# Moving part of the first norm's square sum to ScalarE, and separate completion signals for the mLSTM denominator and numerator products

A Trainium2 kernel in raw Bass, reviewed for correctness before it was run.

## The reference

~~~python
import jax, jax.numpy as jnp
from jax import lax
import numpy as np
D_MODEL = 2048
BATCH = 1
SEQ = 256
DEPTH = 2
N_MIXERS = 2
N_A = (DEPTH + N_MIXERS - 1) // N_MIXERS
N_B = DEPTH // N_MIXERS
EPS = 1e-6
ROPE_THETA = 10000.0
A_HEADS = 16
A_HEAD_DIM = D_MODEL // A_HEADS
A_Q_WIDTH = A_HEADS * A_HEAD_DIM
IDX_HEADS = 16
IDX_DIM = 64
TOPK_MAX = 256
Q_BLOCK = 128
A_OFF_K = A_Q_WIDTH
A_OFF_V = A_OFF_K + A_HEAD_DIM
A_OFF_QI = A_OFF_V + A_HEAD_DIM
A_OFF_KI = A_OFF_QI + IDX_HEADS * IDX_DIM
A_OFF_WI = A_OFF_KI + IDX_DIM
A_IN = A_OFF_WI + IDX_HEADS
B_HEADS = 8
B_V_DIM = D_MODEL // B_HEADS
B_QK_DIM = B_V_DIM // 2
CHUNK = 64
B_OFF_K = B_HEADS * B_QK_DIM
B_OFF_V = 2 * B_HEADS * B_QK_DIM
B_OFF_O = B_OFF_V + B_HEADS * B_V_DIM
B_OFF_G = B_OFF_O + B_HEADS * B_V_DIM
B_IN = B_OFF_G + 2 * B_HEADS
M_INIT = -1e30
D_FF = 5632
CONV_WIDTH = 3
kernel_name = "hybrid_dsa_mlstm_convffn"
def rmsnorm(x, gain):
    xf = x.astype(jnp.float32)
    y = xf * lax.rsqrt(jnp.mean(xf * xf, axis=-1, keepdims=True) + EPS)
    return (y * gain.astype(jnp.float32)).astype(x.dtype)
def rope_tables(seq, dim):
    inv = 1.0 / (ROPE_THETA ** (jnp.arange(0, dim, 2, dtype=jnp.float32) / dim))
    ang = jnp.arange(seq, dtype=jnp.float32)[:, None] * inv[None, :]
    return jnp.cos(ang), jnp.sin(ang)
def apply_rope(x, cos, sin):
    xf = x.astype(jnp.float32)
    half = xf.shape[-1] // 2
    x1, x2 = xf[..., :half], xf[..., half:]
    c = cos[None, :, None, :]
    s = sin[None, :, None, :]
    return jnp.concatenate([x1 * c - x2 * s, x1 * s + x2 * c], axis=-1).astype(x.dtype)
def dsa_mixer(h, w_in, q_gain, k_gain, idx_k_gain, w_out, cos_a, sin_a, cos_i, sin_i):
    bsz, seq, _ = h.shape
    proj = h @ w_in
    q = proj[..., :A_OFF_K].reshape(bsz, seq, A_HEADS, A_HEAD_DIM)
    k = proj[..., A_OFF_K:A_OFF_V].reshape(bsz, seq, 1, A_HEAD_DIM)
    v = proj[..., A_OFF_V:A_OFF_QI]
    qi = proj[..., A_OFF_QI:A_OFF_KI].reshape(bsz, seq, IDX_HEADS, IDX_DIM)
    ki = proj[..., A_OFF_KI:A_OFF_WI].reshape(bsz, seq, 1, IDX_DIM)
    wi = proj[..., A_OFF_WI:].astype(jnp.float32) * (IDX_HEADS ** -0.5 * IDX_DIM ** -0.5)
    q = apply_rope(rmsnorm(q, q_gain), cos_a, sin_a)
    k = apply_rope(rmsnorm(k, k_gain), cos_a, sin_a)[:, :, 0]
    qi = apply_rope(qi, cos_i, sin_i)
    ki = apply_rope(rmsnorm(ki, idx_k_gain), cos_i, sin_i)[:, :, 0]
    n_keep = min(TOPK_MAX, seq // 4)
    qb = min(Q_BLOCK, seq)
    nblk = seq // qb
    key_pos = jnp.arange(seq, dtype=jnp.int32)
    def blocks(t):
        return jnp.swapaxes(t.reshape(bsz, nblk, qb, *t.shape[2:]), 0, 1)
    def attend_block(args):
        q_blk, qi_blk, wi_blk, q_pos = args
        causal = key_pos[None, None, :] <= q_pos[None, :, None]
        rel = jax.nn.relu(jnp.einsum('bqhd,bsd->bqhs', qi_blk, ki))
        score = jnp.einsum('bqhs,bqh->bqs', rel, wi_blk).astype(jnp.float32)
        score = jnp.where(causal, score, -jnp.inf)
        _, sel = lax.top_k(score, n_keep)
        valid = sel <= q_pos[None, :, None]
        k_sel = jax.vmap(lambda kb, ib: kb[ib])(k, sel)
        v_sel = jax.vmap(lambda vb, ib: vb[ib])(v, sel)
        logits = jnp.einsum('bqhd,bqkd->bqhk', q_blk, k_sel).astype(jnp.float32) * (A_HEAD_DIM ** -0.5)
        logits = jnp.where(valid[:, :, None, :], logits, -jnp.inf)
        p = jax.nn.softmax(logits, axis=-1).astype(v.dtype)
        return jnp.einsum('bqhk,bqkd->bqhd', p, v_sel)
    out = lax.map(attend_block, (blocks(q), blocks(qi), blocks(wi), key_pos.reshape(nblk, qb)))
    out = jnp.swapaxes(out, 0, 1).reshape(bsz, seq, A_Q_WIDTH)
    return out @ w_out
def to_chunks(t, nc, cl):
    t = t.reshape(t.shape[0], nc, cl, *t.shape[2:])
    return jnp.swapaxes(jnp.swapaxes(t, 0, 1), 2, 3)
def mlstm_chunkwise(q, k, v, log_i, log_f):
    bsz, seq, nh, dk = q.shape
    dv = v.shape[-1]
    cl = min(CHUNK, seq)
    nc = seq // cl
    tril = jnp.tril(jnp.ones((cl, cl), dtype=bool))
    def step(carry, inp):
        c_mat, n_vec, m = carry
        qj, kj, vj, li, lf = inp
        b = jnp.cumsum(lf, axis=-1)
        a = b + m[..., None]
        dmat = b[..., :, None] - b[..., None, :] + li[..., None, :]
        dmat = jnp.where(tril, dmat, -jnp.inf)
        m_t = jnp.maximum(a, jnp.max(dmat, axis=-1))
        inter = jnp.exp(a - m_t)
        s = jnp.einsum('bhtd,bhsd->bhts', qj, kj) * jnp.exp(dmat - m_t[..., None])
        num = inter[..., None] * jnp.einsum('bhtd,bhdv->bhtv', qj, c_mat) + jnp.einsum('bhts,bhsv->bhtv', s, vj)
        den = inter * jnp.einsum('bhtd,bhd->bht', qj, n_vec) + jnp.sum(s, axis=-1)
        hj = num / jnp.maximum(jnp.abs(den), jnp.exp(-m_t))[..., None]
        b_end = b[..., -1]
        g = b_end[..., None] - b + li
        m_new = jnp.maximum(b_end + m, jnp.max(g, axis=-1))
        decay = jnp.exp(b_end + m - m_new)
        wts = jnp.exp(g - m_new[..., None])
        c_new = decay[..., None, None] * c_mat + jnp.einsum('bhs,bhsd,bhsv->bhdv', wts, kj, vj)
        n_new = decay[..., None] * n_vec + jnp.einsum('bhs,bhsd->bhd', wts, kj)
        return (c_new, n_new, m_new), hj
    init = (jnp.zeros((bsz, nh, dk, dv), jnp.float32),
            jnp.zeros((bsz, nh, dk), jnp.float32),
            jnp.full((bsz, nh), M_INIT, jnp.float32))
    xs = (to_chunks(q, nc, cl), to_chunks(k, nc, cl), to_chunks(v, nc, cl),
          to_chunks(log_i, nc, cl), to_chunks(log_f, nc, cl))
    _, hs = lax.scan(step, init, xs)
    hs = jnp.swapaxes(jnp.swapaxes(hs, 2, 3), 0, 1)
    return hs.reshape(bsz, seq, nh, dv)
def mlstm_mixer(h, w_in, gate_bias, head_gain, w_out):
    bsz, seq, _ = h.shape
    proj = h @ w_in
    f32 = jnp.float32
    q = proj[..., :B_OFF_K].reshape(bsz, seq, B_HEADS, B_QK_DIM).astype(f32)
    k = proj[..., B_OFF_K:B_OFF_V].reshape(bsz, seq, B_HEADS, B_QK_DIM).astype(f32) * (B_QK_DIM ** -0.5)
    v = proj[..., B_OFF_V:B_OFF_O].reshape(bsz, seq, B_HEADS, B_V_DIM).astype(f32)
    o = jax.nn.sigmoid(proj[..., B_OFF_O:B_OFF_G].astype(f32))
    gates = proj[..., B_OFF_G:].astype(f32) + gate_bias.astype(f32)
    log_i = gates[..., :B_HEADS]
    log_f = jax.nn.log_sigmoid(gates[..., B_HEADS:])
    h_tilde = mlstm_chunkwise(q, k, v, log_i, log_f)
    h_norm = rmsnorm(h_tilde, head_gain.reshape(B_HEADS, B_V_DIM))
    h_out = (h_norm.reshape(bsz, seq, B_HEADS * B_V_DIM) * o).astype(h.dtype)
    return h_out @ w_out
def conv_ffn(h, w_up, conv_w, conv_b, w_down):
    up = h @ w_up
    gate, val = up[..., :D_FF], up[..., D_FF:]
    gate = lax.conv_general_dilated(
        gate, conv_w[:, None, :].astype(gate.dtype), window_strides=(1,),
        padding=[(CONV_WIDTH - 1, 0)], dimension_numbers=('NWC', 'WIO', 'NWC'),
        feature_group_count=D_FF) + conv_b
    return (jax.nn.gelu(gate, approximate=False) * val) @ w_down
def setup_inputs(seed: int = 0) -> dict:
    key = jax.random.key(seed)
    ks = jax.random.split(key, 20)
    def nrm(k, shape, scale):
        return jax.random.normal(k, shape, jnp.float32) * scale
    x = nrm(ks[0], (BATCH, SEQ, D_MODEL), 1.0)
    a_norm = 1.0 + nrm(ks[1], (N_A, D_MODEL), 0.02)
    a_w_in = nrm(ks[2], (N_A, D_MODEL, A_IN), D_MODEL ** -0.5)
    a_q_gain = 1.0 + nrm(ks[3], (N_A, A_HEAD_DIM), 0.02)
    a_k_gain = 1.0 + nrm(ks[4], (N_A, A_HEAD_DIM), 0.02)
    a_idx_k_gain = 1.0 + nrm(ks[5], (N_A, IDX_DIM), 0.02)
    a_w_out = nrm(ks[6], (N_A, A_Q_WIDTH, D_MODEL), A_Q_WIDTH ** -0.5)
    b_norm = 1.0 + nrm(ks[7], (N_B, D_MODEL), 0.02)
    b_w_in = nrm(ks[8], (N_B, D_MODEL, B_IN), D_MODEL ** -0.5)
    b_gate_bias = jnp.concatenate([nrm(ks[9], (N_B, B_HEADS), 0.1),
                                   3.0 + nrm(ks[10], (N_B, B_HEADS), 0.1)], axis=-1)
    b_head_norm = 1.0 + nrm(ks[11], (N_B, B_HEADS * B_V_DIM), 0.02)
    b_w_out = nrm(ks[12], (N_B, B_HEADS * B_V_DIM, D_MODEL), (B_HEADS * B_V_DIM) ** -0.5)
    f_norm = 1.0 + nrm(ks[13], (DEPTH, D_MODEL), 0.02)
    f_w_up = nrm(ks[14], (DEPTH, D_MODEL, 2 * D_FF), D_MODEL ** -0.5)
    f_conv_w = nrm(ks[15], (DEPTH, CONV_WIDTH, D_FF), CONV_WIDTH ** -0.5)
    f_conv_b = nrm(ks[16], (DEPTH, D_FF), 0.02)
    f_w_down = nrm(ks[17], (DEPTH, D_FF, D_MODEL), D_FF ** -0.5)
    return {"x": x, "a_norm": a_norm, "a_w_in": a_w_in, "a_q_gain": a_q_gain,
            "a_k_gain": a_k_gain, "a_idx_k_gain": a_idx_k_gain, "a_w_out": a_w_out,
            "b_norm": b_norm, "b_w_in": b_w_in, "b_gate_bias": b_gate_bias,
            "b_head_norm": b_head_norm, "b_w_out": b_w_out,
            "f_norm": f_norm, "f_w_up": f_w_up, "f_conv_w": f_conv_w,
            "f_conv_b": f_conv_b, "f_w_down": f_w_down}
def reference(x, a_norm, a_w_in, a_q_gain, a_k_gain, a_idx_k_gain, a_w_out,
              b_norm, b_w_in, b_gate_bias, b_head_norm, b_w_out,
              f_norm, f_w_up, f_conv_w, f_conv_b, f_w_down):
    seq = x.shape[1]
    cos_a, sin_a = rope_tables(seq, A_HEAD_DIM)
    cos_i, sin_i = rope_tables(seq, IDX_DIM)
    h = x
    for i in range(DEPTH):
        j = i // N_MIXERS
        if i % N_MIXERS == 0:
            h = h + dsa_mixer(rmsnorm(h, a_norm[j]), a_w_in[j], a_q_gain[j], a_k_gain[j],
                              a_idx_k_gain[j], a_w_out[j], cos_a, sin_a, cos_i, sin_i)
        else:
            h = h + mlstm_mixer(rmsnorm(h, b_norm[j]), b_w_in[j], b_gate_bias[j],
                                b_head_norm[j], b_w_out[j])
        h = h + conv_ffn(rmsnorm(h, f_norm[i]), f_w_up[i], f_conv_w[i], f_conv_b[i], f_w_down[i])
    return h
_drawn_inputs = setup_inputs
def setup_inputs(seed=0):
    import zlib
    import numpy as np
    out = dict(_drawn_inputs(seed))
    spreads = {}
    factors = {'a_q_gain': 8.0, 'a_k_gain': 8.0, 'b_norm': 2.98, 'b_head_norm': 6.492, 'f_conv_b': 3.277}
    for name, (base, spread) in spreads.items():
        noise = np.random.default_rng([zlib.crc32(name.encode()), seed]).standard_normal(out[name].shape)
        drawn = base * np.exp(spread * noise) if base else spread * noise
        out[name] = __import__('jax').numpy.asarray(drawn.astype(out[name].dtype))
    for name, factor in factors.items():
        out[name] = (out[name] * factor).astype(out[name].dtype)
    return out
~~~

## The kernel before

This version passed the check below.

Parts that the change does not touch are left out, as marked.

~~~python
from contextlib import ExitStack
import concourse.bass as bass
from concourse import mybir
ALU = mybir.AluOpType
ACT = mybir.ActivationFunctionType
F32 = mybir.dt.float32
F32R = mybir.dt.float32r
AX_X = mybir.AxisListType.X
P = 128
D = 2048
T = 256
KT = D // P
NT = D // P
EPS = 1e-6
FF = 5632
HALF = FF // P // 2
QRT = HALF // 2
A_HEADS = 16
IDX_HEADS = 16
IDX_SCALE = IDX_HEADS ** -0.5 * 64 ** -0.5
N_KEEP = 64
B_HEADS = 8
LAYERS = 2
A_N = 4 + IDX_HEADS // 2 + A_HEADS
N_QI = IDX_HEADS // 2
U_KI, U_WI, U_QI = 0, 1, 2
U_K, U_V, U_Q = U_QI + N_QI, U_QI + N_QI + 1, U_QI + N_QI + 2
KEYS = (U_KI, U_K)
UP_N = 2 * HALF
DN_N = 2 * NT
B_N = 1 + 6 * B_HEADS
FFN_N = 2 * (UP_N + DN_N)
U_A = 0
U_OA = U_A + A_N
U_F0 = U_OA + NT
U_B = U_F0 + FFN_N
U_OB = U_B + B_N
U_F1 = U_OB + NT
U_F = [U_F0, U_F1]
X_A = 0
X_OA = X_A + KT
X_F0 = X_OA + A_HEADS
X_B = X_F0 + NT + 2 * HALF
X_OB = X_B + NT
X_F1 = X_OB + NT
X_F = [X_F0, X_F1]
C_F0 = A_N
C_B = C_F0 + 2 * UP_N
C_F1 = C_B + B_N
C_F = [C_F0, C_F1]
PIECES = [(0, 4, 1), (4, 8, 1), (8, 12, 1), (12, 16, 1)]
OUT_TILES = [(0, 4), (4, 8), (8, 12), (12, 15), (15, 16)]
PIECES_DN = [(0, 4, 1), (4, 8, 1), (8, QRT, 2)]
TURNS = [(0, 0), (0, 1), (1, 0), (1, 1), (0, 2), (1, 2), (0, 3), (1, 3)]
IN_TURNS = {(U + n, p): U * 4 + at + 1 for U in (U_OA, U_OB) for at, (n, p) in enumerate(TURNS)}
def multiplied(U, p=3):
    return IN_TURNS.get((U, p), U * 4 + p + 1) if isinstance(U, int) else U * 4 + (p + 1)
MASKED = -3.0e38
PICKED = -3.39e38
PICKED_TEST = -3.38e38
NEG = -1e30
ROT, LOG, TRN, VAL = 4, 5, 6, 7
class Index:
    def __init__(self, turn, mult, add):
        self.turn, self.mult, self.add = turn, mult, add
    def __add__(self, n):
        return Index(self.turn, self.mult, self.add + n)
    def __sub__(self, n):
        return Index(self.turn, self.mult, self.add - n)
    def __mul__(self, n):
        return Index(self.turn, self.mult * n, self.add * n)
    def __floordiv__(self, n):
        assert self.mult % n == 0
        return Index(self.turn, self.mult // n, self.add // n)
    __radd__, __rmul__ = __add__, __mul__
    def value(self):
        scaled = self.turn * self.mult if self.mult > 1 else self.turn
        return scaled + self.add if self.add else scaled
def num(n):
    return n if isinstance(n, int) else n.value()
# ... lines 81 to 123 left out
def build(nc, xT, a_units, a_out, b_units, b_out, f_up, f_down, consts, tables, cols, norms, conv,
          gate_bias, out):
    with ExitStack() as ctx:
        def sb(name, shape, dt=F32):
            return ctx.enter_context(nc.sbuf_tensor(name, shape, dt))
        def sem(name):
            return ctx.enter_context(nc.semaphore(name))
        hT = sb("hT", [P, NT, T])
        xs = sb("xs", [P, KT, 2, T], F32R)
        mid = sb("mid", [P, HALF, 2, T], F32R)
# ... lines 134 to 139 left out
        cnv = sb("cnv", [P, LAYERS, 2 * HALF, 4])
        gbias = sb("gbias", [64, 1])
        cross = sb("cross", [P, 2, T])
        rB = sb("rB", [P, T])
        acc = sb("acc", [P, T])
        sqp = sb("sqp", [P, T])
        y = sb("y", [P, 2, T])
        ysq = sb("ysq", [P, 2, T])
        qT = sb("qT", [P, 2, T])
        kb = sb("kb", [P, 2, T])
        vT = sb("vT", [P, 2, T])
        hn = sb("hn", [P, 2, T])
        big = sb("big", [P, 2, 3 * P])
        sm = sb("sm", [P, 2, 8, 2])
        scr = sb("scr", [P, 24 * T])
        ident, ones = (con[:, n * P:(n + 1) * P] for n in range(2))
        def scratch(first, size):
            return scr[:, first * T:first * T + size]
        trig = scratch(0, 4 * T).rearrange("p (n t) -> p n t", n=4)
        tab = scratch(4, 6 * T).rearrange("p (n t) -> p n t", n=6)
        CQ, SQ, CK, SK, CKI, SKI = (tab[:, n, :] for n in range(6))
        kT = scratch(10, T)
        kiT = scratch(11, T)
        vN = scratch(12, T).rearrange("p (s d) -> p s d", s=2)
        rp = scratch(13, 2 * T).rearrange("p (n t) -> p n t", n=2)
        score = scratch(15, 3 * P)
        mbias = scr[:, 15 * T + 3 * P:18 * T]
        lg = scratch(18, 3 * P)
        pT = scr[:, 18 * T + 3 * P:21 * T]
        pp = scratch(21, 6 * P).rearrange("p (n t) -> p n t", n=2)
        QBLK = ((0, P), (P, 3 * P))
        wiN = sb("wiN", [P, 2, IDX_HEADS])
        mx8 = sb("mx8", [P, 2, 8])
        mbb = scratch(0, 16 * T).rearrange("p (h n t) -> p h n t", h=B_HEADS, n=2)
        vN2 = scratch(16, 2 * T).rearrange("p (s v) -> p s v", s=2)
        so = scratch(18, 2 * T).rearrange("p (n t) -> p n t", n=2)
        mrow = scr[0:B_HEADS, 20 * T:22 * T]
        bt = scratch(22, 2 * T).rearrange("p (n t) -> p n t", n=2)
        aN = sb("aN", [P, 2, B_HEADS])
        fg = scratch(0, T + 2)
        fc = scratch(2, T)
        fgl = scratch(3, T)
        fv = scratch(4, 2 * T).rearrange("p (n t) -> p n t", n=2)
        mstore = nc.dram_tensor("mstore", (B_HEADS, 2 * T), F32, kind="Internal").ap()
        bank = ctx.enter_context(nc.psum_tensor("bank", [P, 8, 2 * T], F32))
        s_raw = [sem(f"raw_loaded{n}") for n in range(4)]
        s_nrm = sem("norm_gains_loaded")
        s_con = sem("constants_loaded")
        s_tab = sem("tables_loaded")
        s_late = sem("conv_and_bias_loaded")
        s_h0 = [sem(f"x_and_unit0_loaded{n}") for n in range(4)]
        s_hi = sem("weight_hi_ready")
        s_lo = sem("weight_lo_ready")
        s_mm = sem("pieces_multiplied")
        s_cross = sem("cross_copied")
        s_evac = sem("bank_read")
        s_xhi = sem("x_hi_ready")
        s_x = sem("x_ready")
        s_h = sem("h_tile_ready")
        s_acc = sem("squares_summed")
        s_zero = sem("scores_zeroed")
        s_nsum = sem("norm_sum_ready")
        s_nx = sem("norm_mean_ready")
        s_nr = sem("norm_guess_ready")
        s_act = sem("act_steps")
        s_dve = sem("dve_steps")
        s_pool = sem("pool_steps")
        s_clear = sem("pool_cleared")
        s_fc = sem("conv_ready")
        s_fgl = sem("gelu_ready")
        s_fh = sem("gelu_value_ready")
        s_y = sem("projection_ready")
        s_vy = sem("v_wi_ready")
        s_sq = sem("projection_squared")
        s_rot = sem("projection_rotated")
        s_ss = sem("projection_square_sum")
        s_kx = sem("key_mean_ready")
        s_kr = sem("key_guess_ready")
        s_kT = sem("key_ready")
# ... lines 219 to 233 left out
        s_o = sem("attention_out")
        s_gd = sem("gates_dve")
        s_ga = sem("gates_act")
        s_gt = sem("gates_transposed")
        s_bst = sem("m_stored")
        s_bc0 = sem("m_broadcast_first_head")
        s_bc = sem("m_broadcast_other_heads")
        s_bq = sem("mlstm_q_ready")
        s_bk = sem("mlstm_k_ready")
        s_bv = sem("mlstm_v_ready")
        s_bvt = sem("mlstm_v_transposed")
        s_bvn = sem("mlstm_v_natural")
        s_bo = sem("mlstm_o_ready")
        s_boe = sem("mlstm_o_sigmoid")
        s_bS = sem("mlstm_products")
        s_bE = sem("mlstm_decay")
        s_bEm = sem("mlstm_decay_causal")
        s_bP = sem("mlstm_weights")
        s_bnum = sem("mlstm_num_den")
        s_bh = sem("mlstm_h")
        s_bsq = sem("mlstm_h_squared")
        s_bsa = sem("mlstm_squares_added")
        s_bss = sem("mlstm_square_sum")
        s_bx = sem("mlstm_mean")
        s_br = sem("mlstm_guess")
        s_by = sem("mlstm_out")
        s_out = sem("output_stored")
        block = ctx.enter_context(nc.Block())
        @block.sync
        def _(sp):
            def load(src, U, k, width=KT * P):
                if not early(U, 4):
                    sp.wait_ge(s_lo, num((U - 3) * 4))
                sp.dma_start(raw[:, k % 4, 0:width], src).then_inc(s_raw[k % 4], 16)
            sp.dma_start(nrm[:], norms).then_inc(s_nrm, 16)
            for p, (a, z, _) in enumerate(PIECES):
                sp.dma_start(hT[:, a:z, :],
                             xT[a * P:z * P, :].rearrange("(k p) t -> p k t", p=P)).then_inc(s_h0[p], 16)
                sp.dma_start(raw[:, 0, a * P:z * P], a_units[0][:, a * P:z * P]).then_inc(s_h0[p], 16)
# ... lines 273 to 289 left out
            for layer in range(LAYERS):
                for half in range(2):
                    U = U_F[layer] + half * (UP_N + DN_N)
# ... lines 293 to 297 left out
            for n, (a, z) in enumerate(OUT_TILES):
                sp.wait_ge(s_h, 3 * NT + z)
                sp.dma_start(out[a * P:z * P, :].rearrange("(k p) t -> p k t", p=P),
                             hT[:, a:z, :]).then_inc(s_out, 16)
            sp.wait_ge(s_out, 16 * len(OUT_TILES))
        @block.gpsimd
        def _(pool):
            c = Count(pool, s_pool)
            def clear():
                c.step(nc.gpsimd.memset(acc[:], 0.0))
                c.wait()
            def add_square(n):
                c.step(nc.gpsimd.tensor_tensor(sqp[:], tile(hT, n), tile(hT, n), ALU.mult))
                c.wait()
                c.step(nc.gpsimd.tensor_tensor(acc[:], acc[:], sqp[:], ALU.add))
                c.wait()
            def sum_squares(norm):
                pool.wait_ge(s_nsum, num(norm))
                clear()
                def one(n, k):
                    pool.wait_ge(s_h, num((norm - 1) * NT + 1 + n))
                    add_square(n)
                loop(pool, 0, NT, 4, one, c, 8)
                c.step(nc.gpsimd.tensor_copy(sqp[:, 0:1], acc[:, 0:1]))
                c.wait()
                nc.gpsimd.tensor_copy(sqp[:, 1:2], acc[:, 1:2]).then_inc(s_acc, 1)
            four, square = scratch(19, 4 * T), scratch(15, 4 * T)
            for p, (a, z, _) in enumerate(PIECES):
                pool.wait_ge(s_h0[p], 32)
                x4 = hT[:, a:z, :].rearrange("p n t -> p (n t)")
                if p > 1:
                    c.wait()
                c.step(nc.gpsimd.tensor_tensor(square if p else four, x4, x4, ALU.mult))
                if p:
                    c.wait()
                    c.step(nc.gpsimd.tensor_tensor(four, four, square, ALU.add))
            c.wait()
            c.step(nc.gpsimd.tensor_tensor(four[:, 0:2 * T], four[:, 0:2 * T], four[:, 2 * T:4 * T], ALU.add))
            c.wait()
            nc.gpsimd.tensor_tensor(acc[:], four[:, 0:T], four[:, T:2 * T], ALU.add).then_inc(s_acc, 1)
            nc.gpsimd.memset(score, 0.0).then_inc(s_zero, 1)
            def rotate(n, k, width, cos, sin, dst, free=None):
                pool.wait_ge(s_y, num(n + 1))
                src = y[:, k % 2, :]
                step(nc.gpsimd.tensor_tensor(rp[:, 0, :], src, cos, ALU.mult))
                half = width // 2
                for a in range(0, P, half):
                    z = a ^ half
                    step(nc.gpsimd.tensor_tensor(rp[z:z + half, 1, :], src[a:a + half], sin[a:a + half], ALU.mult))
                if free:
                    pool.wait_ge(*free)
                nc.gpsimd.tensor_tensor(dst, rp[:, 0, :], rp[:, 1, :], ALU.add).then_inc(s_rot, 1)
                pool.wait_ge(s_rot, num(n + 1))
            def step(ins):
                c.step(ins)
                c.wait()
            pool.wait_ge(s_zero, 1)
            rotate(0, 0, 64, CKI, SKI, kiT)
            for t in range(N_QI):
# ... lines 357 to 359 left out
            def rotate_query(h, k):
                free = (s_isc, 2 * (N_QI - 1 + h)) if early(h, 2) else (s_log, num(h - 1))
                rotate(h + (N_QI + 2), k, P, CQ, SQ, qT[:, k % 2, :], free)
            pool.wait_ge(s_icomb, num(IDX_HEADS // 2))
            for d in (0, 2):
                blk = score[:, d * P:(d + 1) * P]
                nc.gpsimd.affine_select(out=blk, in_=blk, compare_op=ALU.is_ge, fill=MASKED, base=0,
                                        pattern=[[-1, P]], channel_multiplier=1).then_inc(s_caus, 1)
            step(nc.gpsimd.memset(lg, 0.0))
            for d in (0, 2):
                blk = lg[:, d * P:(d + 1) * P]
                nc.gpsimd.affine_select(out=blk, in_=blk, compare_op=ALU.is_ge, fill=1.0, base=0,
                                        pattern=[[-1, P]], channel_multiplier=1).then_inc(s_mask, 1)
            pool.wait_ge(s_mask, 2)
            for h in (0, 1):
                rotate_query(h, h)
            loop(pool, 2, A_HEADS, 2, rotate_query, c, 6)
            sum_squares(1)
            pool.wait_ge(s_h, num(NT))
            nc.gpsimd.memset(fg[:, 0:2], 0.0).then_inc(s_clear, 1)
            sum_squares(2)
            def add_head_squares(g):
                pool.wait_ge(s_bsq, g + 1)
                if g:
                    pool.wait_ge(s_bss, g)
                nc.gpsimd.tensor_tensor(sqp[:], ysq[:, 0, :], ysq[:, 1, :], ALU.add).then_inc(s_bsa, 1)
            for h in range(B_HEADS):
                if h:
                    add_head_squares(h - 1)
                pool.wait_ge(s_bE, h + 1)
                for d in (0, 2):
                    blk = big[:, h % 2, d * P:(d + 1) * P]
                    nc.gpsimd.affine_select(out=blk, in_=blk, compare_op=ALU.is_ge, fill=0.0, base=0,
                                            pattern=[[1, P]], channel_multiplier=-1).then_inc(s_bEm, 1)
            add_head_squares(B_HEADS - 1)
            pool.wait_ge(s_bss, B_HEADS)
            sum_squares(3)
            nc.gpsimd.memset(fg[:, 0:2], 0.0).then_inc(s_clear, 1)
        @block.scalar
        def _(act):
            c = Count(act, s_act)
            def split(U, k, pieces=PIECES):
                if early(U, 1):
                    act.wait_ge(s_nrm, 16)
# ... lines 404 to 419 left out
            def x_hi(n, norm, sem, value):
                act.wait_ge(sem, num(value))
                nc.scalar.activation(part(xs, n, 0), tile(hT, n), ACT.Copy,
                                     scale=scalar(nrm[:, norm, :], n)).then_inc(s_xhi, 1)
            def guess(dst, tmp, src, done):
# ... lines 425 to 440 left out
            def a_step(i, k):
# ... lines 442 to 445 left out
                for n, U in enumerate(KEYS):
                    late = 1 - n
                    if i == U + 2 + late:
                        act.wait_ge(s_y, num((1, N_QI + 2)[n]))
                        nc.scalar.activation(ysq[:, n, :], y[:, n, :], ACT.Square).then_inc(s_sq, 1)
                    if i == U + 4 + late:
                        act.wait_ge(s_kx, num(n + 1))
# ... lines 453 to 473 left out
                if exists(h - 5, A_HEADS):
                    act.wait_ge(s_o, num(h - 4))
                    nc.scalar.activation(part(mid, h - 5, 0), bank[:, VAL, 0:T], ACT.Copy).then_inc(s_xhi, 1)
                if exists(h - 4, A_HEADS):
                    act.wait_ge(s_pt, num(h - 3))
# ... lines 479 to 481 left out
                if exists(h, A_HEADS):
                    act.wait_ge(s_y, num(h + 11))
                    nc.scalar.activation(ysq[:, j % 2, :], y[:, j % 2, :], ACT.Square).then_inc(s_sq, 1)
                if exists(h - 1, A_HEADS):
                    act.wait_ge(s_ms, num(h))
# ... lines 487 to 513 left out
            def b_step(i, k):
# ... lines 515 to 543 left out
                if r == 1 and exists(g, B_HEADS):
                    act.wait_ge(s_bh, num(g + 1))
                    nc.scalar.activation(ysq[:], hn[:], ACT.Square).then_inc(s_bsq, 1)
                if r == 2 and exists(g, B_HEADS):
                    act.wait_ge(s_bx, num(g + 1))
# ... lines 549 to 564 left out
                if r == 5 and exists(h, B_HEADS):
                    natural(h, 0)
            def natural(h, m):
                act.wait_ge(s_bvt, num(h * 2 + (m + 1)))
                nc.scalar.activation(vN2[:, :, m * P:(m + 1) * P],
                                     bank[:, (TRN, VAL)[m], 0:T].rearrange("p (s v) -> p s v", s=2),
                                     ACT.Copy).then_inc(s_bvn, 1)
            def sigmoid_o(h):
                act.wait_ge(s_bo, num(h * 2 + 2))
                c.step(nc.scalar.activation(so[:], so[:], ACT.Exp, scale=-1.0))
                c.wait()
                c.step(nc.scalar.activation(so[:], so[:], ACT.Ln, bias=1.0))
                c.wait()
                nc.scalar.activation(so[:], so[:], ACT.Exp, scale=-1.0).then_inc(s_boe, 1)
            vT_tmp = kb[:, 0, :]
            act.preload_act_table_set("natural_log_exp_and_others")
            for i in range(20):
                split(i, i)
                a_step(i, i)
            def a_turn(i, k):
                split(U_A + i, U_A + k)
                a_step(i, k)
            loop(act, 20, A_N, 4, a_turn, c, 4)
            def run_out(layer, U0, N_before, tail):
                def turn(i, k):
                    split(U0 + i, U0 + k)
                    out_step(i, k, layer)
                for i in range(4):
                    split(U0 + i, U0 + i)
                    tail(i)
                    out_step(i, i, layer)
                loop(act, 4, NT, 4, turn)
            def a_tail(i):
                for s in ((A_N,), range(A_N + 1, A_N + 7))[i] if i < 2 else ():
                    a_step(s, s)
            def b_tail(i):
                for s in ((B_N,), range(B_N + 1, B_N + 5))[i] if i < 2 else ():
# ... lines 602 to 644 left out
        def _(dve):
            c = Count(dve, s_dve)
            V = nc.vector
            def split(U, k, pieces=PIECES):
                for p, (a, z, inc) in enumerate(pieces):
                    if early(U, 1):
# ... lines 651 to 658 left out
            def evac(U, k, C, k2, dst, done=None, factor=1.0):
                dve.wait_ge(s_cross, num(C + 1))
                V.tensor_tensor(dst, bank[:, k % 4, 0:T], cross[:, k2 % 2, :], ALU.add).then_inc(s_evac, 1)
                dve.wait_ge(s_evac, num(U + 1))
                ins = V.scalar_tensor_tensor(dst, dst, factor, rB[:], ALU.mult, ALU.mult)
# ... lines 664 to 667 left out
            def x_lo(n, norm, X):
                dve.wait_ge(s_xhi, num(X + 1 + n))
                V.scalar_tensor_tensor(part(xs, n, 1), tile(hT, n), scalar(nrm[:, norm, :], n),
                                       part(xs, n, 0).bitcast(F32), ALU.mult, ALU.subtract).then_inc(s_x, 1)
            def exact(x, r, tmp, dst, done=None, factor=1.0):
                step(V.tensor_tensor(tmp, r, r, ALU.mult))
                step(V.tensor_tensor(tmp, tmp, x, ALU.mult))
                step(V.tensor_scalar(tmp, tmp, -0.5 * factor, 1.5 * factor, ALU.mult, ALU.add))
                ins = V.tensor_tensor(dst, r, tmp, ALU.mult)
                if done is None:
# ... lines 678 to 680 left out
            def mean(dst, src, n, done, extra=EPS):
                V.tensor_scalar(dst, src, 1.0 / n, extra, ALU.mult, ALU.add).then_inc(done, 1)
            def norm_factor(norm):
                dve.wait_ge(s_nsum, num(norm + 1))
# ... lines 685 to 733 left out
            def a_step(i, k):
# ... lines 735 to 794 left out
                if exists(h - 5, A_HEADS):
                    dve.wait_ge(s_xhi, num(X_OA + (h - 4)))
                    V.tensor_tensor(part(mid, h - 5, 1), bank[:, VAL, 0:T], part(mid, h - 5, 0).bitcast(F32),
                                    ALU.subtract).then_inc(s_x, 1)
            def add_h(n, U_last, k, units, done):
                dve.wait_ge(s_mm, num(multiplied(U_last)))
                step(V.tensor_tensor(tile(hT, n), tile(hT, n), bank[:, k % 4, 0:T], ALU.add))
                V.tensor_tensor(tile(hT, n), tile(hT, n), bank[:, k % 4, T:2 * T],
                                ALU.add).then_inc(s_evac, units)
                dve.wait_ge(s_evac, num(U_last + 1))
                if done:
                    dve.sem_inc(s_h, 1)
            def out_step(i, k, layer):
                U0 = (U_OA, U_OB)[layer]
                if exists(i - 2, NT):
                    add_h(i - 2, U0 + i - 2, U0 + k - 2, 1, True)
                if exists(i - 3, NT):
                    x_lo(i - 3, 2 * layer + 1, X_F[layer])
            def up_step(i, k, layer, half):
# ... lines 814 to 816 left out
                if k % 2 == 0:
# ... lines 818 to 823 left out
                    if exists(f, HALF):
                        taps = [scalar(cnv[:, layer, :, m], f + half * HALF) for m in range(4)]
                        evac(U0 + i - 2, U0 + k - 2, C0 + i - 2, C0 + k - 2, fg[:, 2:T + 2])
                        step(V.tensor_scalar(fc[:], fg[:, 0:T], taps[0], taps[3], ALU.mult, ALU.add))
                        step(V.scalar_tensor_tensor(fc[:], fg[:, 1:T + 1], taps[1], fc[:], ALU.mult, ALU.add))
                        V.scalar_tensor_tensor(fc[:], fg[:, 2:T + 2], taps[2], fc[:], ALU.mult,
                                               ALU.add).then_inc(s_fc, 1)
                else:
                    f = (i - 3) // 2
# ... lines 833 to 847 left out
            def gates():
                G = B_HEADS
                evac(U_B, U_B, C_B, C_B, y[:, 0, :])
                li, xf, ax, l1 = hn[0:G, 0, :], hn[0:G, 1, :], ysq[0:G, 0, :], big[0:G, 0, 0:T]
                lf, B, a, M = ysq[0:G, 1, :], kb[0:G, 0, :], kb[0:G, 1, :], mrow[:, 0:T]
                step(V.tensor_scalar(li, y[0:G, 0, :], gbias[0:G, :], None, ALU.add))
                step(V.tensor_scalar(xf, y[32:32 + G, 0, :], gbias[32:32 + G, :], None, ALU.add))
                V.scalar_tensor_tensor(ax, xf, -1.0, xf, ALU.mult, ALU.max).then_inc(s_gd, 1)
                step(V.memset(vT[0:G, 1, :], 1.0))
                dve.wait_ge(s_ga, 1)
                step(V.tensor_scalar(lf, xf, 0.0, None, ALU.min))
                step(V.tensor_tensor(lf, lf, l1, ALU.subtract))
                step(V.tensor_tensor_scan(B, vT[0:G, 1, :], lf, 0.0, ALU.mult, ALU.add))
                V.tensor_tensor(a, li, B, ALU.subtract).then_inc(s_gd, 1)
                dve.wait_ge(s_gd, 2)
                step(V.tensor_tensor_scan(M, a, a, MASKED, ALU.max, ALU.max))
                V.tensor_tensor(hn[0:G, 1, :], B, M, ALU.add).then_inc(s_gd, 1)
            def b_evac(i, k, dst, done, factor=1.0):
                evac(U_B + i - 2, U_B + k - 2, C_B + i - 2, C_B + k - 2, dst, done, factor)
            def b_step(i, k):
                if i == 2:
                    gates()
                r = (k - 1) % 6
                h, j = (i - 1) // 6, (k - 1) // 6
                g, l = h - 1, j - 1
                if r == 2 and exists(h, B_HEADS):
                    b_evac(i, k, qT[:, j % 2, :], s_bq)
                if r == 3 and exists(h, B_HEADS):
                    if early(h, 1):
                        dve.wait_ge(s_gt, 1)
                    b_evac(i, k, kb[:, 1, :], s_bk, P ** -0.5)
                if r == 4 and exists(h, B_HEADS):
                    b_evac(i, k, vT[:, 0, :], s_bv)
                if r == 5 and exists(h, B_HEADS):
                    b_evac(i, k, vT[:, 1, :], s_bv)
                    dve.wait_ge(s_bS, num(h + 1))
                    dve.wait_ge(s_bEm, num(h * 2 + 2))
                    V.tensor_tensor(big[:, j % 2, :], bank[:, LOG, 0:3 * P], big[:, j % 2, :],
                                    ALU.mult).then_inc(s_bP, 1)
                if r == 1 and exists(g, B_HEADS):
                    dve.wait_ge(s_bnum, num(g + 1))
                    step(V.tensor_tensor(bt[:, 0, :], bank[:, ROT, 0:T], part(mbb, g, 1), ALU.max))
                    step(V.scalar_tensor_tensor(bt[:, 0, :], bank[:, ROT, 0:T], -1.0, bt[:, 0, :], ALU.mult, ALU.max))
                    step(V.reciprocal(bt[:, 1, :], bt[:, 0, :]))
                    for m in range(2):
                        ins = V.tensor_tensor(hn[:, m, :], bank[:, VAL, m * T:(m + 1) * T], bt[:, 1, :], ALU.mult)
                        if m == 0:
                            c.step(ins)
                    ins.then_inc(s_bh, 1)
                if r in (0, 1) and exists(g, B_HEADS):
                    b_evac(i, k, so[:, r, :], s_bo)
                if r == 2 and exists(g, B_HEADS):
                    dve.wait_ge(s_bss, num(g + 1))
                    mean(bt[:, 0, :], bank[:, ROT, T:2 * T], 2 * P, s_bx)
                if r == 3 and exists(g, B_HEADS):
                    dve.wait_ge(s_br, num(g + 1))
                    exact(bt[:, 0, :], big[:, l % 2, 0:T], bt[:, 1, :], kb_free)
                    dve.wait_ge(s_boe, num(g + 1))
                    for m in range(2):
                        step(V.scalar_tensor_tensor(hn[:, m, :], hn[:, m, :], scalar(nrm[:, 4, :], g * 2 + m),
                                                    kb_free, ALU.mult, ALU.mult))
                        V.tensor_tensor(y[:, m, :], hn[:, m, :], so[:, m, :], ALU.mult).then_inc(s_by, 1)
                if r == 4 and exists(g, B_HEADS):
# ... lines 911 to 990 left out
        def _(pe):
            mm = nc.tensor.matmul
            def unit(U, k, x, X, first=0, bank_of=None, begin=True, end=True, pieces=PIECES,
                     aside={}, only=range(4)):
                b = (k if bank_of is None else bank_of) % 4
# ... lines 996 to 1011 left out
            def norm_sum(norm):
                if norm == 0:
                    pe.wait_ge(s_con, 16)
                pe.wait_ge(s_acc, num(norm + 1))
                mm(bank[:, VAL, 0:T], ones, acc[:], start=True, stop=True).then_inc(s_nsum, 1)
            def a_stage(i, k):
                if i == 1:
                    norm_sum(0)
                for n, U in enumerate(KEYS):
                    if i == U + 2 - n:
                        pe.wait_ge(s_sq, num(n + 1))
                        if n:
                            pe.wait_ge(s_kx, 1)
                        mm(bank[:, ROT, T:2 * T], ones, ysq[:, n, :], start=True, stop=True).then_inc(s_ss, 1)
                for n, U in enumerate((U_WI, U_V)):
                    if i == U + 1:
# ... lines 1028 to 1034 left out
                if isinstance(i, int) and 0 <= i - U_QI - 2 < N_QI:
# ... lines 1036 to 1041 left out
                    for m in range(2):
                        rows = slice(64 * m, 64 * m + 64)
                        for q, (a, z) in enumerate(QBLK):
                            ins = mm(bank[:, LOG + m, a:z], qT[rows, t % 2, q * P:(q + 1) * P], kiT[rows, 0:z - a],
                                     start=True, stop=True)
                        ins.then_inc(s_isc, 1)
                h, j = i - 13, k - 13
# ... lines 1049 to 1058 left out
                if exists(h - 4, A_HEADS):
# ... lines 1060 to 1062 left out
                    else:
                        pe.wait_ge(s_x, num(X_OA + (h - 4)))
                    mm(bank[:, VAL, 0:T], vN[:, 0, :], pT[:, 0:T], start=True, stop=False)
                    mm(bank[:, VAL, P:T], vN[:, 1, :], pT[:, T:3 * P], start=False, stop=True).then_inc(s_o, 1)
                if exists(h - 1, A_HEADS):
                    pe.wait_ge(s_rot, num(h + (N_QI + 2)))
# ... lines 1069 to 1073 left out
                    for q, (a, z) in enumerate(QBLK):
                        ins = mm(bank[:, logits_bank(h - 1), a:z], qT[:, (j - 1) % 2, q * P:(q + 1) * P], kT[:, 0:z - a],
                                 start=True, stop=True)
                    ins.then_inc(s_log, 1)
                if exists(h, A_HEADS):
# ... lines 1079 to 1083 left out
                    for q in range(2):
                        ins = mm(bank[:, ROT, T + q:T + q + 1], ysq[:, j % 2, q * P:(q + 1) * P], ones[:, 0:1],
                                 start=True, stop=True)
                    ins.then_inc(s_ss, 1)
            def b_stage(i, k):
# ... lines 1089 to 1099 left out
                if r == 2 and exists(h, B_HEADS):
                    pe.wait_ge(s_bk, num(h + 1))
                    if not early(h, 1):
                        pe.wait_ge(s_bP, num(h))
                    mm(bank[:, LOG, 0:T], kb[:, 1, 0:P], qT[:, j % 2, :], start=True, stop=True)
                    mm(bank[:, LOG, T:3 * P], kb[:, 1, P:T], qT[:, j % 2, P:T], start=True, stop=True).then_inc(s_bS, 1)
                if r in (3, 4) and exists(h, B_HEADS):
                    m = r - 3
                    pe.wait_ge(s_bv, num(h * 2 + (m + 1)))
                    if early(h, 1):
                        pe.wait_ge(*((s_ga, 3), (s_nx, 3))[m])
                    elif m == 0:
                        pe.wait_ge(s_bvn, num(h * 2 - 1))
                    else:
                        pe.wait_ge(s_bh, num(h))
                    for s in range(2):
                        ins = nc.tensor.transpose(bank[:, (TRN, VAL)[m], s * P:(s + 1) * P],
                                                  vT[:, m, s * P:(s + 1) * P], ident)
                    ins.then_inc(s_bvt, 1)
                if r == 5 and exists(h, B_HEADS):
                    pe.wait_ge(s_bvn, num(h * 2 + 2))
                    pe.wait_ge(s_bP, num(h + 1))
                    if not early(h, 1):
                        pe.wait_ge(s_bx, num(h))
                    wt = big[:, j % 2, :]
                    for m in range(2):
                        v = slice(m * P, (m + 1) * P)
                        mm(bank[:, VAL, m * T:(m + 1) * T], vN2[:, 0, v], wt[:, 0:T], start=True, stop=False)
                        mm(bank[:, VAL, m * T + P:(m + 1) * T], vN2[:, 1, v], wt[:, T:3 * P], start=False, stop=True)
                    mm(bank[:, ROT, 0:T], ones, wt[:, 0:T], start=True, stop=False)
                    mm(bank[:, ROT, P:T], ones, wt[:, T:3 * P], start=False, stop=True).then_inc(s_bnum, 1)
                if r == 0 and exists(g, B_HEADS):
                    pe.wait_ge(s_bsa, num(g + 1))
                    mm(bank[:, ROT, T:2 * T], ones, sqp[:], start=True, stop=True).then_inc(s_bss, 1)
            unit(0, 0, xs, X_A)
            for i in range(1, 20):
                unit(i, i, xs, X_A, aside={0: lambda: a_stage(i - 1, i - 1)})
            def a_turn(i, k):
                unit(U_A + i, U_A + k, xs, X_A, aside={0: lambda: a_stage(i - 1, k - 1)})
            loop(pe, 20, A_N, 4, a_turn)
            def run_out(U0, X0, stage, stages):
                for at, (n, p) in enumerate(TURNS):
                    unit(U0 + n, U0 + n, mid, X0, only=(p,))
                    if at in stages:
                        stage(stages[at], stages[at])
                for n in range(2, 4):
                    unit(U0 + n, U0 + n, mid, X0)
                loop(pe, 4, NT, 4, lambda i, k: unit(U0 + i, U0 + k, mid, X0))
            def run_ffn(layer):
                for half in range(2):
# ... lines 1150 to 1157 left out
                    def down(i, k):
                        if k % 2 == 0:
                            unit(U1 + i, U1 + k, mid, X1, 0, U1 + k, True, False, PIECES_DN)
                        else:
                            unit(U1 + i, U1 + k, mid, X1, QRT, U1 + k - 1, False, True, PIECES_DN)
                    loop(pe, 0, DN_N, 4, down)
            run_out(U_OA, X_OA, a_stage, {at: A_N - 1 + at for at in range(6)})
# ... lines 1165 to 1173 left out
A_DVE = 32
UP_DVE = 8
B_DVE = 20
def kernel(**inputs):
# ... lines 1178 to 1186 left out
    a_cols = np.concatenate([span(ki, wi), span(ki, wi), np.tile(span(wi, wi + IDX_HEADS), 8),
                             span(qi, ki), span(k, qi), span(q, k)])
    i0 = 6144
    gate_rows = np.concatenate([np.tile(span(i0, i0 + 8), 4), np.tile(span(i0 + 8, i0 + 16), 4)])
# ... lines 1191 to 1203 left out
    eye = np.eye(P, dtype=np.float32)
    ones = np.ones((P, P), np.float32)
    tables = []
    for dim in (P, 64):
# ... lines 1208 to 1210 left out
        tables += [np.tile(np.concatenate([cos, cos]), (P // dim, 1)),
                   np.tile(np.concatenate([sin, -sin]), (P // dim, 1))]
    x = arrays["x"]
    ins = {
# ... lines 1215 to 1220 left out
        "f_down": np.stack([down_units(w) for w in arrays["f_w_down"]]),
        "consts": np.concatenate([eye, ones], axis=1),
        "tables": np.concatenate(tables, axis=1),
        "cols": np.stack([arrays["a_q_gain"][0], arrays["a_k_gain"][0], np.tile(arrays["a_idx_k_gain"][0], 2)],
# ... lines 1225 to 1233 left out
    for name, a in ins.items():
        ins[name] = a = np.ascontiguousarray(a)
        args.append(nc.dram_tensor(name, a.shape, mybir.dt.from_np(a.dtype), kind="ExternalInput").ap())
    args.append(nc.dram_tensor("outT", (D, T), F32, kind="ExternalOutput").ap())
# ... lines 1238 to 1241 left out
~~~

## The change

The first RMS norm's square sum is on the start-up path, so the squares of the last four input tiles are taken on ScalarE straight after it splits unit 0, and GpSimd only adds them in. They go into scratch space that the keys and values do not need yet. In the mLSTM head loop, PE now issues the denominator products first under their own semaphore. VectorE can then do the max, abs and reciprocal chain while PE still multiplies the numerator.

~~~diff
--- before.py
+++ after.py
@@ -154,8 +154,9 @@
         scr = sb("scr", [P, 24 * T])
         ident, ones = (con[:, n * P:(n + 1) * P] for n in range(2))
         def scratch(first, size):
             return scr[:, first * T:first * T + size]
+        last_square = scratch(10, 4 * T)
         trig = scratch(0, 4 * T).rearrange("p (n t) -> p n t", n=4)
         tab = scratch(4, 6 * T).rearrange("p (n t) -> p n t", n=6)
         CQ, SQ, CK, SK, CKI, SKI = (tab[:, n, :] for n in range(6))
         kT = scratch(10, T)
@@ -196,8 +197,9 @@
         s_xhi = sem("x_hi_ready")
         s_x = sem("x_ready")
         s_h = sem("h_tile_ready")
         s_acc = sem("squares_summed")
+        s_sq4 = sem("last_tiles_squared")
         s_zero = sem("scores_zeroed")
         s_nsum = sem("norm_sum_ready")
         s_nx = sem("norm_mean_ready")
         s_nr = sem("norm_guess_ready")
@@ -248,9 +250,10 @@
         s_bS = sem("mlstm_products")
         s_bE = sem("mlstm_decay")
         s_bEm = sem("mlstm_decay_causal")
         s_bP = sem("mlstm_weights")
-        s_bnum = sem("mlstm_num_den")
+        s_bden = sem("mlstm_den")
+        s_bnum = sem("mlstm_num")
         s_bh = sem("mlstm_h")
         s_bsq = sem("mlstm_h_squared")
         s_bsa = sem("mlstm_squares_added")
         s_bss = sem("mlstm_square_sum")
@@ -321,17 +324,21 @@
                 c.step(nc.gpsimd.tensor_copy(sqp[:, 0:1], acc[:, 0:1]))
                 c.wait()
                 nc.gpsimd.tensor_copy(sqp[:, 1:2], acc[:, 1:2]).then_inc(s_acc, 1)
             four, square = scratch(19, 4 * T), scratch(15, 4 * T)
+            last = len(PIECES) - 1
             for p, (a, z, _) in enumerate(PIECES):
                 pool.wait_ge(s_h0[p], 32)
                 x4 = hT[:, a:z, :].rearrange("p n t -> p (n t)")
                 if p > 1:
                     c.wait()
-                c.step(nc.gpsimd.tensor_tensor(square if p else four, x4, x4, ALU.mult))
+                if p == last:
+                    pool.wait_ge(s_sq4, 1)
+                else:
+                    c.step(nc.gpsimd.tensor_tensor(square if p else four, x4, x4, ALU.mult))
                 if p:
                     c.wait()
-                    c.step(nc.gpsimd.tensor_tensor(four, four, square, ALU.add))
+                    c.step(nc.gpsimd.tensor_tensor(four, four, last_square if p == last else square, ALU.add))
             c.wait()
             c.step(nc.gpsimd.tensor_tensor(four[:, 0:2 * T], four[:, 0:2 * T], four[:, 2 * T:4 * T], ALU.add))
             c.wait()
             nc.gpsimd.tensor_tensor(acc[:], four[:, 0:T], four[:, T:2 * T], ALU.add).then_inc(s_acc, 1)
@@ -579,8 +586,12 @@
             vT_tmp = kb[:, 0, :]
             act.preload_act_table_set("natural_log_exp_and_others")
             for i in range(20):
                 split(i, i)
+                if i == 0:
+                    a, z, _ = PIECES[-1]
+                    nc.scalar.activation(last_square, hT[:, a:z, :].rearrange("p n t -> p (n t)"),
+                                         ACT.Square).then_inc(s_sq4, 1)
                 a_step(i, i)
             def a_turn(i, k):
                 split(U_A + i, U_A + k)
                 a_step(i, k)
@@ -884,12 +895,13 @@
                     dve.wait_ge(s_bEm, num(h * 2 + 2))
                     V.tensor_tensor(big[:, j % 2, :], bank[:, LOG, 0:3 * P], big[:, j % 2, :],
                                     ALU.mult).then_inc(s_bP, 1)
                 if r == 1 and exists(g, B_HEADS):
-                    dve.wait_ge(s_bnum, num(g + 1))
+                    dve.wait_ge(s_bden, num(g + 1))
                     step(V.tensor_tensor(bt[:, 0, :], bank[:, ROT, 0:T], part(mbb, g, 1), ALU.max))
                     step(V.scalar_tensor_tensor(bt[:, 0, :], bank[:, ROT, 0:T], -1.0, bt[:, 0, :], ALU.mult, ALU.max))
                     step(V.reciprocal(bt[:, 1, :], bt[:, 0, :]))
+                    dve.wait_ge(s_bnum, num(g + 1))
                     for m in range(2):
                         ins = V.tensor_tensor(hn[:, m, :], bank[:, VAL, m * T:(m + 1) * T], bt[:, 1, :], ALU.mult)
                         if m == 0:
                             c.step(ins)
@@ -1121,14 +1133,16 @@
                     pe.wait_ge(s_bP, num(h + 1))
                     if not early(h, 1):
                         pe.wait_ge(s_bx, num(h))
                     wt = big[:, j % 2, :]
+                    mm(bank[:, ROT, 0:T], ones, wt[:, 0:T], start=True, stop=False)
+                    mm(bank[:, ROT, P:T], ones, wt[:, T:3 * P], start=False, stop=True).then_inc(s_bden, 1)
                     for m in range(2):
                         v = slice(m * P, (m + 1) * P)
                         mm(bank[:, VAL, m * T:(m + 1) * T], vN2[:, 0, v], wt[:, 0:T], start=True, stop=False)
-                        mm(bank[:, VAL, m * T + P:(m + 1) * T], vN2[:, 1, v], wt[:, T:3 * P], start=False, stop=True)
-                    mm(bank[:, ROT, 0:T], ones, wt[:, 0:T], start=True, stop=False)
-                    mm(bank[:, ROT, P:T], ones, wt[:, T:3 * P], start=False, stop=True).then_inc(s_bnum, 1)
+                        ins = mm(bank[:, VAL, m * T + P:(m + 1) * T], vN2[:, 1, v], wt[:, T:3 * P],
+                                 start=False, stop=True)
+                    ins.then_inc(s_bnum, 1)
                 if r == 0 and exists(g, B_HEADS):
                     pe.wait_ge(s_bsa, num(g + 1))
                     mm(bank[:, ROT, T:2 * T], ones, sqp[:], start=True, stop=True).then_inc(s_bss, 1)
             unit(0, 0, xs, X_A)
~~~

## The check

The check is the build for the chip, then a run in the instruction-level simulator with its race detector on. The run must end, and the outputs must be finite and agree with the reference within bounds. The ways it can end:

A. it passes
B. a data race: two accesses to the same memory (SBUF, PSUM or DRAM) that nothing orders, a PSUM bank conflict among them
C. a semaphore race: a wait that different increments can meet, or an increment or clear that is not ordered with a wait and can change what the wait sees
D. deadlock or hang: instructions wait on each other for ever, whether the build finds the cycle, the simulator stops, or the run times out
E. NaN or inf turns up in an output or on the way
F. wrong values: finite, but they differ from the reference by more than the check allows
G. a read of memory that was never written or still holds another tile's data, or an access out of bounds
H. the build refuses the kernel: no space, an operand or instruction that the hardware rules do not allow, or a check of the builder such as low-precision accumulation
I. the chip stops the program with an error

## The review, before the run

**1. `last_square = scratch(10, 4 * T)`, the riskiest buffer.** It covers scratch tiles 10 to 13, which are also `kT` (10), `kiT` (11), `vN` (12) and the first half of `rp` (13).
- It is clear of its early neighbours. `trig` is 0–3, `tab` is 4–9, `square` is 15–18 and `four` is 19–22.
- ScalarE writes it once with `.then_inc(s_sq4, 1)`. GpSimd reads it once after `pool.wait_ge(s_sq4, 1)`. One increment meets one wait.
- The first overwrite by GpSimd is `rp` in `rotate(0, 0, ...)`. The `c.wait()` after the PIECES loop has already retired the add that reads `last_square`.
- `kT` and `vN` come from evacuated projections, and `evac` multiplies by `rB`. That needs `s_nsum`, hence `s_acc`, which the final GpSimd add raises after the read. Any engine that writes them is therefore behind the read.
- `mbb` covers the same bytes, but only from layer B on.

**2. `hT` read by ScalarE.** The new activation follows `split(0, 0)`, whose body is partly hidden. That split must read `raw[:, 0]` for all four pieces. Each `s_h0[p]` carries two DMAs of 16, so the safe wait is 32, and 32 also covers `hT[:, 12:16, :]`. The first write to `hT` after loading is `add_h`, far behind `s_acc`. This hidden wait deserves the least trust.

**3. GpSimd counts.**
- p=0 takes one step, p=1 and p=2 take two each, and p=3 now takes one instead of two.
- `Count` tracks the smaller total, and no visible wait by another engine uses `s_pool`.
- At p=3 the same count is waited for twice, which is harmless.
- `four` is read only after the p=2 add has retired.
- No cycle is visible: ScalarE's unit 0 work needs only loads, and GpSimd then waits on ScalarE.

**4. Numerics and table set.** `ACT.Square` is already used under the preloaded set. The operand is 1024 contiguous fp32 values per partition. A last-bit difference in a per-token norm factor should not disturb the selection, because a common positive query scale does not change its order and keys are normalised again.

**5. `s_bden` and `s_bnum`.** Per head, PE waits for `s_bvn`, `s_bP` and, after head 0, `s_bx`. It then writes ROT twice, raises `s_bden`, writes VAL four times and raises `s_bnum`. Each semaphore rises once per head, to 8. VectorE waits for `g + 1` on each, so values match over all heads.
- The reciprocal chain reads only `bank[:, ROT, 0:T]`, `mbb` and `bt`. The two VAL reads stay behind `dve.wait_ge(s_bnum, num(g + 1))`.
- While VectorE reads ROT, PE writes VAL, a different bank. The Trainium skill's PSUM page makes a collision a matter of the same bank and quadrant, so this overlap is allowed.
- PE's next ROT write is the r == 0 square sum. It waits for `s_bsa`, which follows `s_bsq` and `s_bh`, hence VectorE's ROT reads. The next head's ROT write also waits for `s_bx`.
- `s_bnum` now sits on the last matmul of the stage. A wait that used it to mean "PE has finished with `wt` and `vN2`" still holds. The TensorE page says matmuls complete in program order, so it covers all six.
- `ins` leaves the loop as the m = 1 second matmul, the right one to carry the increment.

**6. Written-bits.** ROT opens with `start=True` on 0:T and accumulates on P:T. Its other half, T:2T, holds a finished sum whose data is not cleared and which `s_bx` shows was read. VAL keeps its m = 0, then m = 1 order, so the second start clears bits only after the first group is complete.

**7. `bt`, `hn` and `B_DVE`.** `bt` is rewritten earlier than before, but its ScalarE reader finished before VectorE passed `s_br` for the previous head. `hn` is written at the same point as before. The number of VectorE steps is unchanged, so `B_DVE = 20` holds.

Chances: A 0.93, B 0.03, C 0.01, D 0.01, E 0.003, F 0.007, G 0.004, H 0.005, I 0.001.

Forecast: A.

## The result

The version passed the check.

## Which parts matter

Each of these was run through the same check:

- the change without its part at lines 888 to 892 (from `dve.wait_ge(s_bnum, num(g + 1))`) of the kernel before: passed the check
- the change without its part at lines 1125 to 1130 (from `for m in range(2):`) of the kernel before: deadlocked ("DeadlockException: Deadlock detected! / simulate(): machine quiescent with 16 timeline(s) still parked — deadlock: /   core 0 I-1147: parked on SemWait { wait: SyncWait { sync_type: semaphore, id: 177, ant_name: Some("mlstm_h_squared"), wait_mode: sem_ge_imm, wait_value: Some(1), wait_reg: None }, receive_overhead_ns: 35 }")

## Why

The whole version passed with the race detector on. Two leave-out runs cover the mLSTM change. None covers the square sum.

**Denominator and numerator semaphores.** Per head, PE writes `bank[:, ROT, 0:T]` twice and raises `s_bden`. It then writes VAL four times and raises `s_bnum` through `ins.then_inc(s_bnum, 1)`, where `ins` is the m = 1 closing matmul. VectorE waits `dve.wait_ge(s_bden, num(g + 1))` before its ROT reads and `dve.wait_ge(s_bnum, num(g + 1))` before its VAL reads. Each semaphore rises once per head and is waited for at `g + 1`, so 8 meets 8.

The run without the VectorE part decides one point. There VectorE waits for `s_bnum` before everything, nothing waits for `s_bden`, and the check still passed. So PE's new order is sound alone, and the later increment still covers both banks.

The run without the PE part shows the other direction. There PE raises only `s_bnum`, and no printed line raises `s_bden`. By the printed code, in order:
- PE finishes head 0's r == 5 stage and holds nothing back except that increment.
- VectorE reaches its r == 1 step for g = 0, counted as i = 8, since (8 − 1) // 6 − 1 = 0 and (8 − 1) % 6 = 1. It waits for `s_bden` to reach 1 and parks before `ins.then_inc(s_bh, 1)`.
- ScalarE parks at `act.wait_ge(s_bh, num(g + 1))`, ahead of the Square that raises `s_bsq`.
- GpSimd parks at `pool.wait_ge(s_bsq, g + 1)` with g = 0.

The message names `mlstm_h_squared` with value 1, which fits that last wait. The missing increment, on PE, lies three engines upstream of it, behind ScalarE and VectorE. The other parked timelines are not printed.

**PSUM reuse.** VectorE now reads ROT while PE may write VAL, which is another bank. PE's next printed ROT write, the r == 0 square sum, waits for `s_bsa`. That follows `s_bsq` and `s_bh`, hence VectorE's ROT reads. The next head's transpose into VAL waits `pe.wait_ge(s_bh, num(h))`. Dropping VectorE's second wait would leave no printed wait between PE's VAL products and VectorE's VAL reads (not run).

**`last_square`.** It covers scratch tiles 10 to 13, away from `tab` (4–9), `square` (15–18) and `four` (19–22). ScalarE writes it, and `pool.wait_ge(s_sq4, 1)` orders GpSimd's one read. `kT`, `kiT`, `vN` and half of `rp` reuse those bytes. The `c.wait()` after the PIECES loop retires the read before GpSimd writes `rp`. Values that come through `evac` need `rB`, hence `s_nsum` and `s_acc`, which rises after the read. Placing the squares at `scratch(15, 4 * T)` would have collided with GpSimd's own `square` (not run).

**`hT` read by ScalarE.** The new activation has no wait of its own and stands on `split(0, 0)`, part of which is left out. Each `s_h0[p]` takes two DMA increments of 16, so only 32 proves that both landed. A wait for 16 on the last piece could be met without `hT` (not run). The pass under the race detector indicates that the ordering exists, but no printed line shows it.

**Not settled.** No run isolates the square-sum parts, and no run shows whether either part saves time.

## On a chip

The Trainium skill's PSUM page makes a collision a matter of one bank and quadrant, and by the printed code the PE writes that may overlap VectorE's ROT reads go to VAL and other banks, not to ROT, so that page gives no reason to expect an error on a chip. The activation page gives Square a table budget of 1 ULP, so the last four tiles' squares may differ in the last bit from GpSimd's products. Nothing shown measures the speed on a chip.

## The review in hindsight

The forecast was right. The deciding step was counting both new semaphores against their waits and seeing that "`ins` leaves the loop as the m = 1 second matmul, the right one to carry the increment". The run with VectorE's old waits confirmed the claim that a wait on `s_bnum` still covers all the stage's matmuls.

The review also traced `last_square` to its later owners through `rB`, `s_nsum` and `s_acc`, and named the hidden wait in `split(0, 0)` as the least trusted place. That was fair, since no printed line closes it.

One small gap: it did not follow `memset(score, 0.0)`, which overwrites part of `square`. The `c.wait()` at the head of the p = 3 trip retires the last read of `square`, so the order holds.

## What to carry to other kernels

When one completion semaphore is split in two, check that every new wait has its producer's increment in the same change; with the PE part left out, the program hung and the message named a wait three engines downstream. Check that the semaphore the old waits name is raised by the last instruction of the stage, on an engine whose instructions complete in order, and that each old wait still covers what it covered before. When a temporary borrows scratch that has later owners, follow each first overwrite back to the temporary's last read. When an engine gains a read of loaded data, find the wait on that engine that proves the load, and count the DMA increments sharing its semaphore.
